# A change to a kernel

A Trainium2 kernel in raw Bass. Each change is traced through the code before it is run; then its result is given, and at the end why.

## The inputs

From the reference program:

~~~python
D_MODEL = 1024
BATCH = 1
SEQ = 256
DEPTH = 2
CHUNK = 64
Q_BLOCK = 128
HEAD_DIM = 64
N_HEADS_DIFF = 4
N_HEADS_SB = 4
N_HEADS_FOX = 4
DIFF_VDIM = 2 * HEAD_DIM
WIDTH_DIFF = N_HEADS_DIFF * DIFF_VDIM
WIDTH_SB = N_HEADS_SB * HEAD_DIM
WIDTH_FOX = N_HEADS_FOX * HEAD_DIM
N_BRANCH = 3
ROPE_THETA = 10000.0
N_EXPERTS = 8
TOP_K = 2
D_FF = 3584
ALPHA = (2 * DEPTH) ** 0.25
BETA = (8 * DEPTH) ** -0.25
N_DENSE = (DEPTH + 1) // 2
N_MOE = DEPTH // 2
SPLIT_SIZES = (
    N_HEADS_DIFF * 2 * HEAD_DIM,
    N_HEADS_DIFF * 2 * HEAD_DIM,
    WIDTH_DIFF,
    WIDTH_SB, WIDTH_SB, WIDTH_SB,
    WIDTH_FOX, WIDTH_FOX, WIDTH_FOX,
    N_HEADS_FOX,
    N_BRANCH * D_MODEL,
)
N_IN = sum(SPLIT_SIZES)
kernel_name = "hybrid_diff_stickbreak_fox_moe_deepnorm"
~~~

The reference program's inputs, by name, type and shape:

~~~text
x: float32 [1, 256, 1024]
ln_in_g: float32 [1024]
ln_in_b: float32 [1024]
w_in: float32 [2, 1024, 6148]
b_forget: float32 [2, 4]
lam_q1: float32 [2, 64]
lam_k1: float32 [2, 64]
lam_q2: float32 [2, 64]
lam_k2: float32 [2, 64]
diff_norm_g: float32 [2, 128]
w_up_diff: float32 [2, 512, 1024]
w_up_sb: float32 [2, 256, 1024]
w_up_fox: float32 [2, 256, 1024]
w_out: float32 [2, 1024, 1024]
ln_mix_g: float32 [2, 1024]
ln_mix_b: float32 [2, 1024]
ln_ffn_g: float32 [2, 1024]
ln_ffn_b: float32 [2, 1024]
w_gate_dense: float32 [1, 1024, 3584]
w_up_dense: float32 [1, 1024, 3584]
w_down_dense: float32 [1, 3584, 1024]
w_router: float32 [1, 1024, 8]
b_router: float32 [1, 8]
w_gate_moe: float32 [1, 8, 1024, 3584]
w_up_moe: float32 [1, 8, 1024, 3584]
w_down_moe: float32 [1, 8, 3584, 1024]
~~~

## The kernel

This version passes the check below. Parts that the changes do not touch are left out, as marked.

~~~python
import math
from collections import namedtuple
from contextlib import ExitStack
import numpy as np
import concourse.bass as bass
from concourse import mybir
F32 = mybir.dt.float32
F32R = mybir.dt.float32r
I32 = mybir.dt.int32
ALU = mybir.AluOpType
ACT = mybir.ActivationFunctionType
AX = mybir.AxisListType.X
P = 128
D = 1024
SEQ = 256
DEPTH = 2
TILES = SEQ // P
KT = D // P
CHUNK = 64
HD = 64
N_EXP = 8
D_FF = 3584
FC = D_FF // 512
# ... lines 24 to 29 stand in the diff
MIX_BASE = [0, MIX_UNITS + ITEM_UNITS]
DENSE_BASE = MIX_UNITS
MOE_BASE = 2 * MIX_UNITS + ITEM_UNITS
U_F, U_GATE, U_UP, U_OUT = 12, 14, 26, 32
SLOTS_A, SLOTS = 7, 16
FIRST_SLOTS = (10, 11, 2, 3, 4, 5, 8, 9, 12, 13, 16, 17, 20, 21, 6, 7, 0, 1, 14, 15, 18, 19)
IN_CAT, IN_UPPER, IN_ACT = 20, 21, 18
RING = tuple(slot for slot in FIRST_SLOTS if slot < SLOTS)
LOOP_SLOTS = 14
HRING, MOE_HRING = 4, 3
KIND = "SSBSSBSS"
POS_RANK = [0, 7, 1, 6, 5, 2, 4, 3]
FIRST_EXPERT = N_EXP - 1
CAP = {"B": 128, "S": 64}
SEQUENCE = [(kind, position) for position, kind in enumerate(KIND)]
STATIC_ITEMS = len(SEQUENCE) - 1
ITEM_AT = [MOE_BASE + ITEM_UNITS * i for i in range(len(SEQUENCE))]
LOOP_BASE = ITEM_AT[STATIC_ITEMS]
LEVELS = 3
OVER, PLACES = 5, LEVELS * N_EXP
POSITIONS = 8 + OVER
Groups = namedtuple("Groups", "width units gate up down")
WHOLE = Groups([1024, 1024, 1024, 512], [4, 4, 4, 2], [0, 8, 20, 32], [4, 12, 24, 34], [16, 28, 36, 40])
SMALL_MIX = 1920
RT = 824
GROUPS = [("diff", 1), ("sb", 1), ("fox", 1), ("diff", 0), ("sb", 0), ("fox", 0)]
BANK = [2, 2, 4, 2, 4, 2]
Q_BLK = {"diff": 0, "sb": 8, "fox": 12}
K_BLK = {"diff": 4, "sb": 10, "fox": 14}
CAT_OFF = {"diff": 0, "sb": 512, "fox": 768}
FREED_BY = [0, 1, 1, 2, 3, 4]
ROUNDS_BEFORE = [0, 2, 4, 6, 7, 8]
ROUNDS = 9
JOB = [(0, 0, 2), (0, 1, 3), (1, 0, 4), (1, 1, 5)]
HEADS_JOB = [(1, 0, 4), (1, 1, 5), (0, 0, 2), (0, 1, 4)]
MERGED_JOB = [(0, 0, 6), (1, 0, 7), (0, 1, 4), (1, 1, 5)]
LATE_JOB = [(0, 0, 4), (0, 1, 5), (1, 0, 6), (1, 1, 7)]
SCATTER_BANKS = (4, 5, 6, 7)
COLS = {}
N_CONST = 0
for _name, _n in (("ident", P), ("tri", TILES * SEQ), ("iota", P), ("iota64", P), ("iota8", N_EXP),
                  ("lower", N_EXP * N_EXP), ("tie", N_EXP), ("posrank", N_EXP), ("caps", PLACES), ("overj", OVER),
                  ("mfox", 256), ("mdiff", 256), ("msb", 256),
                  ("cos", TILES * HD), ("sin", TILES * HD), ("negsel", NF * P)):
    COLS[_name] = (N_CONST, N_CONST + _n)
    N_CONST += _n
PARAM_LOADS = 6
def mix_words(k):
    if U_F <= k < U_GATE:
        return 4 * NF
    return 1024 if U_UP <= k < U_OUT and (k - U_UP) % 3 else 2048
def constants():
    c = np.zeros((P, N_CONST), np.float32)
    def put(name, value):
        a, b = COLS[name]
        c[:, a:b] = np.broadcast_to(value, (P, b - a))
    p = np.arange(P)
    s = np.arange(SEQ)
    put("ident", np.eye(P))
    put("tri", np.concatenate([(p[:, None] + P * k <= s[None, :]) for k in range(TILES)], 1))
    put("iota", p[None, :] + 1)
    put("iota64", p[None, :] % 64 + 1)
    put("iota8", np.arange(N_EXP)[None, :])
    put("lower", np.tril(np.ones((N_EXP, N_EXP)), -1).reshape(1, -1))
    put("tie", np.array([1e6 if e == FIRST_EXPERT else 7.0 - e for e in range(N_EXP)])[None, :])
    put("posrank", np.array(POS_RANK)[None, :])
    put("caps", np.array([CAP[k] + CAP["S"] * i for i in range(LEVELS) for k in KIND])[None, :])
    put("overj", np.arange(OVER)[None, :])
    q, k = p[:, None] + P, np.arange(SEQ)[None, :]
    put("mfox", np.where(k <= q, 0.0, NEG))
    put("mdiff", np.where(k // CHUNK <= q // CHUNK, 0.0, NEG))
    put("msb", np.where(k < q, 0.0, NEG))
    half = HD // 2
    inv = (np.float32(10000.0) ** (-np.arange(half, dtype=np.float32) / np.float32(half))).astype(np.float32)
    ang = (s.astype(np.float32)[:, None] * inv[None, :]).astype(np.float32)
# ... lines 105 to 111 stand in the diff
    def put(k, w, r0, r1, c0, c1):
        part = w[:, r0:r1, c0:c1].reshape(DEPTH, -1, P, c1 - c0).transpose(0, 2, 1, 3)
        stream[:, k, :, 0:mix_words(k)] = part.reshape(DEPTH, P, -1)
    for hk in range(2):
        r = 512 * hk
        for cc in range(6):
            put(2 * cc + hk, w_in, r, r + 512, 512 * cc, 512 * cc + 512)
            put(U_GATE + 2 * cc + hk, w_in, r, r + 512, QKV + NF + 512 * cc, QKV + NF + 512 * cc + 512)
        put(U_F + hk, w_in, r, r + 512, QKV, QKV + NF)
        for cc in range(2):
            put(U_OUT + 2 * hk + cc, w_out, r, r + 512, 512 * cc, 512 * cc + 512)
    for cc in range(2):
        for b, w in enumerate((w_up_diff, w_up_sb, w_up_fox)):
            put(U_UP + 3 * cc + b, w, 0, w.shape[1], 512 * cc, 512 * cc + 512)
    return stream
def item_stream(w_gate, w_up, w_down):
    n = w_gate.shape[0]
    stream = np.empty((n, ITEM_UNITS, P, 2048), w_gate.dtype)
    for f in range(FC):
        k = 6 * f - 2 if f else 0
        for j, w in enumerate((w_gate, w_up)):
            part = w[0, :, 512 * f:512 * f + 512].reshape(2, 4, P, 512).transpose(0, 2, 1, 3)
            stream[0, k + 2 * j:k + 2 * j + 2] = part.reshape(2, P, 2048)
        k = 6 * f + 8 if f < FC - 1 else ITEM_UNITS - 2
        part = w_down[0, 512 * f:512 * f + 512, :].reshape(2, 2, P, D).transpose(0, 2, 1, 3)
        stream[0, k:k + 2] = part.reshape(2, P, 2048)
    w0 = 0
    for g in range(4):
        width, units = WHOLE.width[g], WHOLE.units[g]
        for k, w in ((WHOLE.gate[g], w_gate), (WHOLE.up[g], w_up)):
            part = w[1:, :, w0:w0 + width].reshape(n - 1, units, KT // units, P, width)
# ... lines 143 to 182 left out
def build(nc, x, consts, ln_in, w_mix, b_forget, lam_qk, diff_g,
          ln_mix, ln_ffn, w_router, b_router, w_item, out):
    with ExitStack() as ctx:
        cursor = [18 * 1024]
        def at(name, shape, dt, offset):
            return nc.alloc_sbuf_tensor_at(name, shape, dt, offset=offset)
        def size(shape):
            return (int(np.prod(shape[1:])) * 4 + 31) // 32 * 32
        def place(name, shape, dt=F32):
            offset = cursor[0]
            cursor[0] += size(shape)
            return at(name, shape, dt, offset)
        top = 229344 // 64 * 64
        ring_b_at = top - (SLOTS - SLOTS_A - 1) * 8192
        def place_in_b(slot):
            return 14 - slot + 2 * (slot % 2)
        def ring_at(slot):
            return ring_a_at + slot * 8192 if slot <= SLOTS_A else ring_b_at + place_in_b(slot) * 8192
        ring_a_at = cursor[0]
        cursor[0] += SLOTS_A * 8192
        raw_a = at("raw_a", [P, SLOTS_A + 1, 2048], F32, ring_a_at)
        lo_a = at("lo_a", [P, SLOTS_A + 1, 2048], F32R, ring_a_at)
        w_hi_at = cursor[0]
        w_hi = place("w_hi", [P, HRING, 2048], F32R)
        h = place("h", [P, TILES, D])
        act_at = cursor[0]
        act_hi = place("act_hi", [P, KT, SEQ], F32R)
        act_lo = place("act_lo", [P, KT, SEQ], F32R)
        cat_at = cursor[0]
        cat = place("cat", [P, TILES, D])
        small = place("small", [P, 64])
# ... lines 214 to 220 stand in the diff
        prob_even = place("prob_even", [P, 2048])
        prob_odd = place("prob_odd", [P, 1024])
        gates_at = top - 56 * 1024
        assert cursor[0] <= gates_at, cursor[0]
        cursor[0] = gates_at
        gates = place("gates", [P, TILES, 3, D])
        sb_tmp = place("sb_tmp", [P, 1024])
        wT = place("wT", [P, 2, 4, P])
        v_sb = place("v_sb", [P, TILES, D])
        qkT_at = cursor[0]
        qkT = place("qkT", [P, 16, SEQ])
        assert cursor[0] <= top, cursor[0]
        q_stage = at("q_stage", [P, 2, TILES, 512], F32, p_at)
        ln_gb = at("ln_gb", [P, 2, D], F32, p_at)
        hd_hi = at("hd_hi", [P, KT, SEQ], F32R, qkT_at)
        hd_lo = at("hd_lo", [P, KT, SEQ], F32R, qkT_at + KT * SEQ * 4)
        cursor[0] = gates_at
        d_sig = place("d_sig", [P, TILES, 512])
        d_hid = place("d_hid", [P, TILES, 512])
        dhid_hi = place("dhid_hi", [P, 2, TILES, 4, P], F32R)
        dhid_lo = place("dhid_lo", [P, 2, TILES, 4, P], F32R)
        assert cursor[0] <= gates_at + TILES * 3 * D * 4
        ln_gb_last = at("ln_gb_last", [P, 2, D], F32, ring_at(LAST_PARAMS))
        raw_x = at("raw_x", [P, 2, 2048], F32, w_hi_at + 2 * 8192)
        raw_upper = at("raw_upper", [P, 2048], F32, w_hi_at + 8192)
        raw_cat = at("raw_cat", [P, 2048], F32, cat_at)
        raw_act = at("raw_act", [P, 2, 2048], F32, act_at)
        raw_b = at("raw_b", [P, SLOTS - SLOTS_A - 1, 2048], F32, ring_b_at)
        lo_b = at("lo_b", [P, SLOTS - SLOTS_A - 1, 2048], F32R, ring_b_at)
        x_rt = at("x_rt", [P, KT, SEQ], F32, act_at)
        cursor[0] = act_at
# ... lines 252 to 255 left out
        cursor[0] = shared_at
        rt = place("rt", [P, RT])
        sig_at = cursor[0]
        sig = place("sig", [P, 1024])
        hid_at = cursor[0]
        hid = place("hid", [P, 1024])
        d_at = cursor[0]
        d_hi = place("d_hi", [P, D], F32R)
        d_lo = at("d_lo", [P, D], F32R, hid_at)
        d_end = at("d_end", [P, D], F32, d_at)
        hidT = at("hidT", [P, 6, P], F32, d_at)
        prod = at("prod", [P, 512], F32, sig_at + 512 * 4)
        scat = place("scat", [P, TILES, P], F32R)
        gath = place("gath", [P, TILES, P])
        x_small = at("x_small", [P, KT, 64], F32, cst_at + COLS["tri"][0] * 4)
        assert cursor[0] <= ring_b_at, (cursor[0], ring_b_at)
# ... lines 272 to 282 left out
        def raw_pair(slot):
            if slot >= SLOTS:
                return (raw_act if slot == IN_ACT else raw_x).rearrange("p a n -> p (a n)")
            both = raw_a[:, slot:slot + 2, :] if slot <= SLOTS_A else raw_b[:, place_in_b(slot):place_in_b(slot) + 2, :]
            return both.rearrange("p a n -> p (a n)")
        def w_lo(slot):
            return lo_a[:, slot, :] if slot <= SLOTS_A else lo_b[:, place_in_b(slot), :]
        def w_upper(g):
            return f_hi[:, F_PART[g], :] if g in F_PART else w_hi[:, HI_SLOT[g], :]
        def c(name):
            a, b = COLS[name]
            return cst[:, a:b]
        ident = c("ident")
        iota = c("iota")
        tri = c("tri").rearrange("p (k s) -> p k s", k=TILES)
        used, used_mix = [0], [0]
        sq = sb_tmp[:, 0:512]
        def scratch(n):
            a = used_mix[0]
            used_mix[0] += n
            return small_mix[:, a:a + n]
        def kept(n):
            a = used[0]
            used[0] += n
            return small[:, a:a + n]
        lamq = scratch(DEPTH * 4 * HD).rearrange("p (l m d) -> p l m d", l=DEPTH, m=4)
        diffg = scratch(P)
        bfc = scratch(DEPTH)[0:NF, :]
        diffg2 = scratch(DEPTH * P).rearrange("p (l f) -> p l f", l=DEPTH)
        lam_s = scratch(2)
        lam_e = scratch(2)
        lam = scratch(1)
# ... lines 315 to 320 stand in the diff
        psum_s = scratch(8)
        rsum = scratch(8)
        f_row = scratch(SEQ)[0:NF, :]
        assert used_mix[0] <= SMALL_MIX, used_mix[0]
        b_rt = kept(N_EXP)
        mv = kept(TILES * 2).rearrange("p (t m) -> p t m", t=TILES)
        bst = kept(TILES * 12).rearrange("p (t c m) -> p t c m", t=TILES, c=2)
        rv = kept(4)
        idle = kept(1)
        rr = kept(4)
        rn = kept(4)
        half_sums = kept(TILES * 2)
        minus_mean = kept(TILES)
        spread = kept(TILES)
        tiny = kept(1)
        assert used[0] <= 64, used[0]
        rused = [0]
        def route(n):
            a = rused[0]
            rused[0] += n
            return rt[:, a:a + n]
        def by_tile(n):
            return route(TILES * n).rearrange("p (t e) -> p t e", t=TILES)
        logits = by_tile(N_EXP)
        sel = by_tile(N_EXP)
        oh1 = by_tile(N_EXP)
        oh2 = by_tile(N_EXP)
        ahead = by_tile(N_EXP)
        dd = by_tile(1)
        ee = by_tile(1)
        w1 = by_tile(1)
        w2 = by_tile(1)
# ... lines 353 to 374 left out
        def sem(name):
            return ctx.enter_context(nc.semaphore(name))
        s_raw = [sem(f"raw_loaded_{s}") for s in range(SLOTS_A)]
        s_pair = [sem(f"pair_loaded_{s}") for s in range(SLOTS // 2 + 2)]
        s_in_cat = sem("unit_in_cat_loaded")
        s_in_upper = sem("unit_in_upper_loaded")
        s_last = [sem(f"block_{j}_of_last_unit_loaded") for j in range(2)]
        s_hi = sem("hi_split")
        s_lo = sem("lo_split")
        s_used = sem("unit_used")
        s_cst = sem("const_loaded")
        s_par = sem("params_loaded")
        s_x = [sem(f"x_loaded_{t}") for t in range(TILES)]
        s_id = sem("ident_loaded")
        s_gbf = sem("first_ln_params_loaded")
        s_gb = sem("ln_params_loaded")
        s_gbl = sem("last_ln_params_loaded")
        s_lnd = sem("ln_params_used")
        s_h = sem("h_ready")
        s_tp = sem("transposed")
        s_tph = sem("transposed_hi")
        s_tpl = sem("transposed_lo")
        s_y = sem("first_tile_summed")
        s_rv = sem("variance_ready")
        s_rr = sem("root_ready")
        s_mn = sem("mean_ready")
        s_sq = sem("squares_summed")
        s_idle = sem("one_ready")
        s_lam = sem("lambda_sums")
        s_lame = sem("lambda_exps")
        s_rope = sem("rope_done")
        s_qev = sem("qkv_copied")
        s_qt = sem("qk_transposed")
        s_qte = sem("qk_copied")
        s_fx = sem("forget_logit")
# ... lines 410 to 415 stand in the diff
        s_sbl = sem("sb_log_done")
        s_ei = sem("exp_input")
        s_ex = sem("exp_done")
        s_w = sem("weights_ready")
        s_wt = sem("weights_transposed")
        s_wte = sem("weights_copied")
        s_pv = sem("pv_done")
        s_pve = sem("pv_copied")
        s_rms = sem("rms_done")
        s_gl = sem("gate_logits_copied")
        s_sg = sem("gates_done")
        s_gm = sem("branches_gated")
        s_pch = sem("first_branches_added")
        s_half = sem("first_branches_of_right_half_added")
        s_mrg = sem("merged")
        s_dsig = sem("dense_sigmoid")
        s_dgs = sem("dense_silu")
        s_dhd = sem("dense_hidden")
        s_dtr = sem("dense_hidden_transposed")
        s_dth = sem("dense_hidden_hi")
        s_dtl = sem("dense_hidden_lo")
        s_rta = sem("router_tokens_copied_left")
        s_rtv = sem("router_tokens_copied_right")
        s_lg = sem("router_logits")
        s_rd = sem("router_gap")
        s_re = sem("router_exp")
        s_sel = sem("experts_selected")
        s_rk = sem("ranks_summed")
        s_tab = sem("items_listed")
        s_S = sem("gather_matrix")
        s_ga = sem("tokens_gathered")
# ... lines 447 to 483 left out
        class Item:
            def __init__(self, i, turn=None):
# ... lines 486 to 493 left out
                self.at = ITEM_AT[i]
            def unit(self, k):
                return self.at + k if self.turn is None else self.turn * ITEM_UNITS + (self.at + k)
            def split(self, k):
                return SPLIT_INDEX[self.at + k]
            def arrival(self, k):
                semaphore, n = arrival(self.at + k)
# ... lines 501 to 504 left out
            def hi_slot(self, k):
                return HI_SLOT[self.at + k]
            def hi_free(self, k):
                return HI_BEFORE[self.at + k] + 1
# ... lines 509 to 526 left out
        def scores_of(g):
            m, keys = groups_of(*GROUPS[g])
            half = m * keys // 2
# ... lines 530 to 540 left out
        def _(sp):
# ... lines 542 to 574 left out
            sp.dma_start(cst[:, P:N_CONST], consts[:, P:N_CONST]).then_inc(s_cst, 16)
# ... lines 576 to 622 left out
        def _(pool):
            pool.wait_ge(s_raw[3], 16)
            pool.dma_start(lamq, lam_qk.rearrange("(o l) m d -> o l m d", o=1).to_broadcast([P, DEPTH, 4, HD])).then_inc(s_par, 16)
# ... lines 626 to 642 left out
        def _(act):
            link_count = [0]
            def link(ins):
                link_count[0] += 1
                ins.then_inc(s_ach, 1)
                act.wait_ge(s_ach, link_count[0])
# ... lines 649 to 680 left out
            def mixer(l):
# ... lines 682 to 729 left out
                def exps_first(g):
                    kind, t = GROUPS[g]
                    m, keys = groups_of(kind, t)
                    if kind == "sb":
# ... lines 734 to 736 left out
                        buf = prob(g)[:, 0:m * keys]
# ... lines 738 to 740 left out
                def exps(g):
                    kind, t = GROUPS[g]
                    m, keys = groups_of(kind, t)
                    act.wait_ge(s_ei, l * 6 + (g + 1))
                    buf = prob(g)
                    if kind == "sb":
                        nc.scalar.activation(buf[:, 0:m * keys], sb_tmp[:, 0:m * keys], ACT.Exp).then_inc(s_ex, 1)
                        return
                    for j in range(m):
                        ins = nc.scalar.activation(buf[:, j * keys:(j + 1) * keys], buf[:, j * keys:(j + 1) * keys],
# ... lines 751 to 871 left out
            def item(it, before=None, split_from=0, residual=None):
                def splits(first, last, of=it):
                    for k in range(first, last + 1):
                        if of is None or not of.big:
                            return
                        slot = slot_of(of.at + k)
# ... lines 878 to 973 left out
        def _(dve):
            link_count = [0]
            def link(ins):
                link_count[0] += 1
                ins.then_inc(s_dch, 1)
                dve.wait_ge(s_dch, link_count[0])
            def split(g, n=2048):
                slot = slot_of(g)
                dve.wait_ge(s_hi, SPLIT_INDEX[g] + 1)
                nc.vector.tensor_tensor(w_lo(slot)[:, 0:n], raw(slot)[:, 0:n],
                                        w_upper(g)[:, 0:n].bitcast(F32), ALU.subtract).then_inc(s_lo, 1)
# ... lines 985 to 997 left out
            def normalise(src, t, gb):
# ... lines 999 to 1001 left out
                for cols in halves:
                    ins = nc.vector.scalar_tensor_tensor(h[:, t, cols], src[:, t, cols], mv[:, t, 0:1], gb[:, 0, cols],
                                                         ALU.subtract, ALU.mult)
# ... lines 1005 to 1073 left out
            def transposed_lo(job, hi, lo, steps=range(4), layout=JOB):
                for step in steps:
# ... lines 1076 to 1078 left out
                    nc.vector.tensor_tensor(lo[part], ps[:, bank, :].rearrange("p (k n) -> p k n", k=4),
                                            hi[part].bitcast(F32), ALU.subtract).then_inc(s_tpl, 1)
            def mixer(l):
# ... lines 1082 to 1084 left out
                def rope(cc):
                    dve.wait_ge(s_used, nb + (2 * cc + 2))
                    for t in range(TILES):
                        src = ps[:, 2 * cc + t, :].rearrange("p (m h d) -> p m h d", m=8, h=2)
                        dst = q_stage[:, cc, t, :].rearrange("p (m h d) -> p m h d", m=8, h=2)
                        swp = sb_tmp[:, 512 * (t % 2):512 * (t % 2) + 512].rearrange("p (m h d) -> p m h d", m=8, h=2)
                        def table(name, hh):
                            a = COLS[name][0] + HD * t + HD // 2 * hh
                            return cst[:, a:a + HD // 2].unsqueeze(1).to_broadcast([P, 8, HD // 2])
                        for hh in range(2):
                            nc.vector.tensor_tensor(dst[:, :, hh, :], src[:, :, hh, :], table("cos", hh), ALU.mult)
                            ins = nc.vector.tensor_tensor(swp[:, :, hh, :], src[:, :, 1 - hh, :], table("sin", hh), ALU.mult)
# ... lines 1097 to 1112 left out
                nc.vector.tensor_scalar(f_x, ps[0:NF, 6, 0:SEQ], bfc[:, l:l + 1], None, ALU.add).then_inc(s_fx, 1)
                dve.wait_ge(s_fln, l + 1)
                link(nc.vector.scalar_tensor_tensor(f_l, f_x, 0.0, f_l, ALU.min, ALU.subtract))
                nc.vector.tensor_tensor_scan(f_row, f_l, f_l, 0.0, ALU.add, ALU.min).then_inc(s_Fr, 1)
                dve.wait_ge(s_lame, l + 1)
                link(nc.vector.tensor_tensor(lam, lam_e[:, 0:1], lam_e[:, 1:2], ALU.subtract))
                link(nc.vector.tensor_scalar(neg_lam, lam, LAM_INIT[l], -1.0, ALU.add, ALU.mult))
                def group_first(g):
                    kind, t = GROUPS[g]
                    m, keys = groups_of(kind, t)
                    buf = prob(g)[:, 0:m * keys]
                    b3 = buf.rearrange("p (m k) -> p m k", m=m)
                    mask = c("m" + kind)[:, SEQ - keys:SEQ]
                    mask3 = mask.unsqueeze(1).to_broadcast([P, m, keys])
# ... lines 1127 to 1129 left out
                    def score(j):
                        pos = place_of(g, j)
                        o = pos % (m // 2) * keys
                        return z[:, pos // (m // 2), o:o + keys]
                    dve.wait_ge(s_sc, l * 6 + (g + 1))
                    if kind == "sb":
                        u = sb_tmp[:, 0:m * keys]
# ... lines 1137 to 1144 left out
                        ins = nc.vector.tensor_tensor(halves(u), z, halves(buf), ALU.subtract)
# ... lines 1146 to 1161 left out
                    link(nc.vector.tensor_reduce(negmax[:, 0:m], b3, AX, ALU.max, negate=True))
                    dve.sem_inc(s_ei, 1)
                def group_last(g):
                    kind, t = GROUPS[g]
                    m, keys = groups_of(kind, t)
                    if kind == "sb":
                        return
                    b3 = prob(g)[:, 0:m * keys].rearrange("p (m k) -> p m k", m=m)
                    dve.wait_ge(s_ex, l * 6 + (g + 1))
                    link(nc.vector.reciprocal(rsum[:, 0:m], psum_s[:, 0:m]))
                    if kind == "diff":
                        link(nc.vector.tensor_scalar(rsum[:, 4:8], rsum[:, 4:8], neg_lam, None, ALU.mult))
                    ins = nc.vector.tensor_tensor(b3, b3, rsum[:, 0:m].unsqueeze(2).to_broadcast([P, m, keys]), ALU.mult)
                    if kind == "diff":
                        link(ins)
                        ins = nc.vector.tensor_tensor(b3[:, 0:4, :], b3[:, 0:4, :], b3[:, 4:8, :], ALU.add)
                    ins.then_inc(s_w, 1)
                def rms(g, meanwhile=None):
                    t = GROUPS[g][1]
                    o = cat[:, t, 0:512]
                    o3 = o.rearrange("p (h v) -> p h v", h=4)
                    dve.wait_ge(s_pve, l * 6 + (g + 1))
                    link(nc.vector.tensor_tensor(sq, o, o, ALU.mult))
                    link(nc.vector.tensor_reduce(rv[:, 0:4], sq.rearrange("p (h v) -> p h v", h=4), AX, ALU.add))
                    nc.vector.tensor_scalar(rv[:, 0:4], rv[:, 0:4], 0.25 / P, 0.25e-6, ALU.mult, ALU.add).then_inc(s_rv, 1)
                    if meanwhile:
                        meanwhile()
                    refine(4, rn[:, 0:4])
                    link(nc.vector.tensor_tensor(o3, o3, rn[:, 0:4].unsqueeze(2).to_broadcast([P, 4, P]), ALU.mult))
                    nc.vector.tensor_tensor(o3, o3, diffg.unsqueeze(1).to_broadcast([P, 4, P]), ALU.mult).then_inc(s_rms, 1)
                split(nb + U_GATE + 3)
# ... lines 1193 to 1198 stand in the diff
                    group_first(g)
                    split(nb + U_GATE + 2 * g + 3, words(U_GATE + 2 * g + 3))
                    group_last(g)
                    if g == 4:
                        group_first(5)
                    split(nb + U_GATE + 2 * g + 4, words(U_GATE + 2 * g + 4))
                    if g == 2:
                        rms(0)
                split(nb + U_UP + 1, words(U_UP + 1))
                group_last(5)
                rms(3, lambda: transposed_lo(l * 4 + 1, hd_hi, hd_lo, (0, 1), HEADS_JOB))
                split(nb + U_UP + 2, words(U_UP + 2))
                transposed_lo(l * 4 + 1, hd_hi, hd_lo, (2, 3), HEADS_JOB)
                def gated(cc, b):
                    dve.wait_ge(s_used, nb + (U_UP + 3 * cc + b + 1))
                    for t in range(TILES):
                        dve.wait_ge(s_sg, l * 4 + (2 * cc + t + 1))
                        gate = gates[:, t, b, 512 * cc:512 * cc + 512]
                        ins = nc.vector.tensor_tensor(gate, gate, ps[:, 2 * b + t, :], ALU.mult)
                    ins.then_inc(s_gm, 1)
                for b in range(3):
                    split(nb + U_UP + b + 3, words(U_UP + b + 3))
                    gated(0, b)
                dve.wait_ge(s_gm, l * 6 + 3)
                for t in range(TILES):
                    dve.wait_ge(s_pch, l * 2 + (t + 1))
                    m = cat[:, t, 0:512]
                    nc.vector.tensor_tensor(m, m, gates[:, t, 2, 0:512], ALU.add).then_inc(s_mrg, 1)
                split(nb + U_OUT, words(U_OUT))
                gated(1, 0)
# ... lines 1229 to 1260 left out
            def dense():
# ... lines 1262 to 1273 left out
                def hidden_lo(f):
                    dve.wait_ge(s_dth, f + 1)
                    nc.vector.tensor_tensor(dhid_lo[:, f % 2].rearrange("p t b n -> p t (b n)"), ps[:, 2:4, :],
                                            dhid_hi[:, f % 2].rearrange("p t b n -> p t (b n)").bitcast(F32), ALU.subtract).then_inc(s_dtl, 1)
# ... lines 1278 to 1302 left out
            def copy_down_lo(it):
                for half in range(2):
                    cols = slice(512 * half, 512 * half + 512)
                    dve.wait_ge(s_dA, it.n * 2 + (half + 1))
                    nc.vector.tensor_tensor(d_lo[:, cols], ps[:, 4 + half, :], d_hi[:, cols].bitcast(F32), ALU.subtract).then_inc(s_dV, 1)
# ... lines 1308 to 1315 left out
            def tokens_lo(n, banks):
                for b in range(2):
                    dve.wait_ge(s_xh, n * 2 + (b + 1))
                    nc.vector.tensor_tensor(x_lo[:, 4 * b:4 * b + 4, :], ps[:, banks[b], :].rearrange("p (k n) -> p k n", k=4),
                                            x_hi[:, 4 * b:4 * b + 4, :].bitcast(F32), ALU.subtract).then_inc(s_xl, 1)
# ... lines 1321 to 1328 left out
            def item(it, before=None, split_from=0, lists=None):
                def splits(first, last, of=it):
                    for k in range(first, last + 1):
                        if of is None or not of.big:
                            return
                        slot = slot_of(of.at + k)
                        parts = WHOLE_UNIT if k else UNIT_PIECES
                        for piece, cols in enumerate(parts):
                            dve.wait_ge(s_hi, of.split(k) + 2 - len(parts) + piece)
                            nc.vector.tensor_tensor(w_lo(slot)[:, cols], raw(slot)[:, cols], w_hi[:, of.hi_slot(k), cols].bitcast(F32),
                                                    ALU.subtract).then_inc(s_lo, 1)
# ... lines 1340 to 1357 left out
                def hidden_lo(g):
                    if it.big:
                        n = it.of.width[g] // P
                        dve.wait_ge(s_th, it.n * 4 + (g + 1))
                        nc.vector.tensor_tensor(hid_lo[:, 0:n, :].rearrange("p b n -> p (b n)"),
                                                sums(6, n * P),
                                                hid_hi[:, 0:n, :].rearrange("p b n -> p (b n)").bitcast(F32), ALU.subtract).then_inc(s_tl, 1)
# ... lines 1365 to 1386 left out
                hidden_lo(0)
                dve.wait_ge(s_sT, it.n + 1)
                gather_matrix(column(item_rk, it.next_col()), it.x_big())
                if not it.big:
                    dve.wait_ge(s_sTe, it.n + 1)
                    nc.vector.memset(ps[64:128, 4, :], 0.0)
                    nc.vector.memset(ps[0:64, 5, :], 0.0).then_inc(s_zr, 1)
                splits_to(6)
                gate_silu(1)
                splits_to(7)
                if lists and lists[3]:
                    lists[3]()
                splits_to(8)
                hidden(1)
                splits_to(9)
                if lists and lists[4]:
                    lists[4]()
                splits_to(10)
                hidden_lo(1)
                splits_to(11)
                gate_silu(2)
                splits_to(12)
                hidden(2)
                splits_to(13)
                hidden_lo(2)
                splits_to(14)
                gate_silu(3)
                splits_to(15)
                hidden(3)
                splits_to(16)
                hidden_lo(3)
# ... lines 1418 to 1423 stand in the diff
                cols = slice(512 * piece, 512 * piece + 512)
                dve.wait_ge(s_hi, piece + 1)
                nc.vector.tensor_tensor(w_lo(slot_of(0))[:, cols], raw(slot_of(0))[:, cols],
                                        w_upper(0)[:, cols].bitcast(F32), ALU.subtract).then_inc(s_lo, 1)
            def first_normalise(t):
                halves = [slice(0, 512), slice(512, 1024)]
                for cols in halves:
                    ins = nc.vector.scalar_tensor_tensor(h[:, t, cols], h[:, t, cols], mv[:, t, 0:1], ln_gb[:, 0, cols],
                                                         ALU.subtract, ALU.mult)
                link(ins)
                for cols in halves:
                    nc.vector.scalar_tensor_tensor(h[:, t, cols], h[:, t, cols], rn[:, t:t + 1], ln_gb[:, 1, cols],
                                                   ALU.mult, ALU.add).then_inc(s_h, 1)
            for t in range(TILES):
                dve.wait_ge(s_x[t], 16)
                for b in range(2):
                    statistics(h, t, b)
                link(nc.vector.bn_aggr(mv[:, t, :], bst[:, t].rearrange("p c m -> p (c m)")))
            nc.vector.tensor_scalar(rv[:, 0:TILES], mv[:, :, 1], 1e-5, 0.25, ALU.add, ALU.mult).then_inc(s_rv, 1)
            refine(TILES, rn[:, 0:TILES])
            dve.wait_ge(s_gbf, 16)
            first_normalise(0)
            transposed_lo(0, act_hi, act_lo, (0,))
            first_split(0)
            first_split(1)
            transposed_lo(0, act_hi, act_lo, (1,))
            first_split(2)
            first_split(3)
            first_normalise(1)
            transposed_lo(0, act_hi, act_lo, (2,))
            split(1)
            transposed_lo(0, act_hi, act_lo, (3,))
            dve.wait_ge(s_h, norm_done(0, TILES - 1, 1))
            dve.sem_inc(s_lnd, 1)
            split(2)
            dve.wait_ge(s_cst, 16)
            mixer(0)
            dense()
            mixer(1)
            nc.vector.memset(tab, 0.0)
            nc.vector.tensor_copy(vals[:, 4, :], c("iota8"))
            e16 = [P, TILES, N_EXP]
            e88 = [P, N_EXP, N_EXP]
            e288 = [P, TILES, N_EXP, N_EXP]
            def wide(a):
                return a.to_broadcast(e16)
            dve.wait_ge(s_lg, 1)
            link(nc.vector.tensor_tensor(logits, ps[:, 0:TILES, 0:N_EXP], b_rt.unsqueeze(1).to_broadcast(e16), ALU.add))
            other, own = logits.unsqueeze(2).to_broadcast(e288), logits.unsqueeze(3).to_broadcast(e288)
            lower = c("lower").rearrange("p (a b) -> p a b", a=N_EXP).unsqueeze(1).to_broadcast(e288)
            nc.vector.tensor_tensor(pair_gt, other, own, ALU.is_gt)
            link(nc.vector.tensor_tensor(pair_eq, other, own, ALU.is_equal))
            link(nc.vector.tensor_tensor(pair_eq, pair_eq, lower, ALU.mult))
            link(nc.vector.tensor_tensor(pair_gt, pair_gt, pair_eq, ALU.add))
            link(nc.vector.tensor_reduce(ahead, pair_gt, AX, ALU.add))
            link(nc.vector.tensor_scalar(sel, ahead, 1.5, None, ALU.is_lt))
            dve.sem_inc(s_sel, 1)
            link(nc.vector.tensor_scalar(oh1, ahead, 0.0, None, ALU.is_equal))
            link(nc.vector.tensor_tensor(oh2, sel, oh1, ALU.subtract))
            link(nc.vector.tensor_tensor(ahead, oh2, oh1, ALU.subtract))
            link(nc.vector.tensor_tensor(ahead, ahead, logits, ALU.mult))
            nc.vector.tensor_reduce(dd.rearrange("p t e -> p (t e)"), ahead, AX, ALU.add).then_inc(s_rd, 1)
            dve.wait_ge(s_rk, 1)
            link(nc.vector.tensor_tensor(rkm, ps[:, 6, 0:TILES * N_EXP].rearrange("p (t e) -> p t e", t=TILES), sel, ALU.mult))
            gather_matrix(lambda t: rkm[:, t, FIRST_EXPERT:FIRST_EXPERT + 1], False)
            link(nc.vector.tensor_copy(cnt, ps[:, 7, 0:N_EXP]))
            def positions():
                link(nc.vector.scalar_tensor_tensor(key, cnt, 8.0, c("tie"), ALU.mult, ALU.add))
                pair = prod[:, 0:64].rearrange("p (a b) -> p a b", a=N_EXP)
# ... lines 1493 to 1523 left out
            def overflow():
# ... lines 1525 to 1528 left out
                nc.vector.tensor_tensor(halves[:, 0:2], item_rk[:, :, 0:N_EXP].unsqueeze(2).to_broadcast([P, 2, LEVELS, N_EXP]),
                                        caps.unsqueeze(1).to_broadcast([P, 2, LEVELS, N_EXP]), ALU.subtract)
                link(nc.vector.tensor_copy(halves[:, 2:5], tab[:, 2:5, 0:N_EXP].unsqueeze(2).to_broadcast([P, 3, LEVELS, N_EXP])))
                link(nc.vector.tensor_tensor_scan(inc, ov2, ov2, 0.0, ALU.add, ALU.max))
                link(nc.vector.tensor_tensor(exc, inc, ov2, ALU.subtract))
# ... lines 1534 to 1580 left out
        def _(pe):
            def product(dst, xh, xl, wh, wl, start, stop):
                nc.tensor.matmul(dst, xh, wh, start=start, stop=False)
                nc.tensor.matmul(dst, xh, wl, start=False, stop=False)
                return nc.tensor.matmul(dst, xl, wh, start=False, stop=stop)
# ... lines 1586 to 1648 left out
            def mixer(l):
# ... lines 1650 to 1659 left out
                def unit_pair(cc, parts_of):
                    g = nb + 2 * cc
                    pe.wait_ge(s_lo, SPLIT_INDEX[g + 1] + 1)
                    for c0, t, bank, o in parts_of:
                        for kt in range(KT):
                            wh, wl = parts(g + kt // 4)
                            a = kt % 4 * 512 + c0
                            dst = ps[:, bank, o:o + 256]
                            if t is None:
                                ins = product(dst, wh[:, a:a + P], wl[:, a:a + P], act_hi[:, kt, :], act_lo[:, kt, :],
                                              kt == 0, kt == KT - 1)
                            else:
                                ins = product(dst, act_hi[:, kt, t * P:t * P + P], act_lo[:, kt, t * P:t * P + P],
# ... lines 1673 to 1681 left out
                    if cc in (4, 5):
                        pe.wait_ge(s_qev, l * 4 + (cc - 3))
                    b = 2 * (cc % 2)
                    turned = [(P * k, None, b + k // 2, 256 * (k % 2)) for k in range(4)]
                    if 0 < cc < 3:
                        for hk in range(2):
                            unit(nb + 2 * cc + hk, (b, b + 1), range(4 * hk, 4 * hk + 4), 512, act_hi, act_lo, hk == 0, hk == 1)
                    elif cc == 3:
                        unit_pair(cc, turned)
                    elif cc == 4:
                        unit_pair(cc, [(0, t, b, 256 * t) for t in range(TILES)] + turned[2:])
                    elif cc == 5:
                        unit_pair(cc, turned[:2] + [(256, t, b + 1, 256 * t) for t in range(TILES)])
                    if cc in (1, 2):
                        qk_transposes(cc - 1)
                for hk in range(2):
                    g = nb + U_F + hk
                    pe.wait_ge(s_lo, SPLIT_INDEX[g] + 1)
                    wh, wl = parts(g)
                    for j in range(4):
                        kt = 4 * hk + j
                        ins = product(ps[0:NF, 6, 0:SEQ], wh[:, NF * j:NF * j + NF], wl[:, NF * j:NF * j + NF],
                                      act_hi[:, kt, :], act_lo[:, kt, :], kt == 0, kt == KT - 1)
                    ins.then_inc(s_used, 1)
                def scores(g):
                    kind, t = GROUPS[g]
                    m, keys = groups_of(kind, t)
                    if g == 0:
                        pe.wait_ge(s_qte, l * 2 + 2)
                        pe.wait_ge(s_qev, l * 4 + 4)
# ... lines 1712 to 1718 stand in the diff
                        o = pos % (m // 2) * keys
                        return z[:, pos // (m // 2), o:o + keys]
                    for blk in range(m // 2):
                        for j in (2 * blk, 2 * blk + 1):
                            r = HD * (j % 2)
                            q = qkT[r:r + HD, Q_BLK[kind] + blk, t * P:t * P + P]
                            k = qkT[r:r + HD, K_BLK[kind] + blk, 0:keys]
# ... lines 1726 to 1733 stand in the diff
                    m, keys = groups_of(kind, t)
                    buf = prob(g)
                    if kind == "sb":
                        pe.wait_ge(s_ex, l * 6 + (g + 1))
                    else:
                        pe.wait_ge(s_w, l * 4 + {0: 1, 2: 2, 3: 3, 5: 4}[g])
                    if g == 0:
                        pe.wait_ge(s_Fc, l + 1)
                    else:
                        pe.wait_ge(s_pve, l * 6 + (g if t else g - 1))
                    for r in range(t + 1):
                        for hh in range(4):
                            o = (hh if kind == "diff" else place_of(g, hh)) * keys + r * P
                            ins = nc.tensor.transpose(ps[:, turned_bank(g, r), hh * P:hh * P + P], buf[:, o:o + P], ident)
                        ins.then_inc(s_wt, 1)
                def heads(g):
                    kind, t = GROUPS[g]
                    pe.wait_ge(s_wte, l * ROUNDS + (ROUNDS_BEFORE[g] + t + 1))
                    width = P if kind == "diff" else HD
                    for hh in range(4):
                        for r in range(t + 1):
                            v0 = CAT_OFF[kind] + hh * width
                            ins = nc.tensor.matmul(ps[:, heads_bank(g), hh * width:(hh + 1) * width],
                                                   wT[:, turned_bank(g, r) - 6, hh, :],
                                                   v_sb[:, r, v0:v0 + width], start=(r == 0), stop=(r == t))
                    ins.then_inc(s_pv, 1)
                def gate_unit(g, hk):
                    unit(nb + U_GATE + 2 * g + hk, (0, 1), range(4 * hk, 4 * hk + 4), 512, act_hi, act_lo, hk == 0, hk == 1)
                pe.wait_ge(s_qev, l * 4 + 3)
                gate_unit(0, 0)
                scores(0)
                gate_unit(0, 1)
                pe.wait_ge(s_Fr, l + 1)
                for t in range(TILES):
                    ins = nc.tensor.transpose(ps[:, 7, NF * t:NF * t + NF], f_row[:, t * P:t * P + P], ident[0:NF, 0:NF])
# ... lines 1769 to 1913 left out
            def item(it, before=None):
                def project(g, first, bank, second_half=None):
                    units, width = it.of.units[g], it.of.width[g]
                    n, cols = KT // units, min(512, width)
                    for u in range(units):
# ... lines 1919 to 1921 left out
                        slot = slot_of(it.at + k)
# ... lines 1923 to 1948 left out
                def down(g, units=None):
# ... lines 1950 to 1955 left out
                    for u in units or range(it.of.units[g]):
                        k = it.of.down[g] + u
                        slot = slot_of(it.at + k)
# ... lines 1959 to 2063 left out
def kernel(**inputs):
# ... lines 2065 to 2069 left out
    sent = {
# ... lines 2071 to 2075 left out
        "lam_qk": _np.stack([a["lam_q1"], a["lam_k1"], a["lam_q2"], a["lam_k2"]], axis=1),
        "diff_g": a["diff_norm_g"],
        "ln_mix": _np.stack([a["ln_mix_g"], a["ln_mix_b"]], axis=1),
        "ln_ffn": _np.stack([a["ln_ffn_g"], a["ln_ffn_b"]], axis=1),
# ... lines 2080 to 2091 left out
    args.append(nc.dram_tensor("out_h", (1, SEQ, D), F32, kind="ExternalOutput").ap())
# ... lines 2093 to 2095 left out
~~~

## The check

Each version is built for the chip and then run in the instruction-level simulator with its race detector on. The run must end, and the outputs must be finite and agree with the reference within bounds. A version can fail by a data race, a semaphore race, a deadlock, NaN or inf, wrong values, a read of memory that it has not written, or a refusal by the build. The simulator fills memory that was never written with NaN and refuses most reads of bytes that still belong to an earlier tile.

## Change 1, to the kernel above

~~~diff
--- before.py
+++ after.py
@@ -24,6 +24,7 @@
 ALPHA = (2 * DEPTH) ** 0.25
 QKV = 3072
 NF = 4
+LO_ROW = 32
 NEG = -1e30
 LAM_INIT = [0.8 - 0.6 * math.exp(-0.3 * l) for l in range(DEPTH)]
 MIX_UNITS, ITEM_UNITS = 36, 42
@@ -105,7 +106,8 @@
     cos, sin = np.cos(ang), np.sin(ang)
     put("cos", np.concatenate([np.tile(cos[P * t:P * t + P], (1, 2)) for t in range(TILES)], 1))
     put("sin", np.concatenate([np.concatenate([-sin[P * t:P * t + P], sin[P * t:P * t + P]], 1) for t in range(TILES)], 1))
-    put("negsel", np.repeat(-np.eye(P, NF), P, axis=1))
+    both = np.eye(P, NF) + np.eye(P, NF, -LO_ROW)
+    put("negsel", np.repeat(-both, P, axis=1))
     return c
 def mixer_stream(w_in, w_up_diff, w_up_sb, w_up_fox, w_out):
     stream = np.zeros((DEPTH, MIX_UNITS, P, 2048), w_in.dtype)
@@ -214,7 +216,9 @@
         f_hi = place("f_hi", [P, 2, 4 * NF], F32R)
         cst_at = cursor[0]
         cst = place("cst", [P, N_CONST])
+        negsel = at("cst_r", [P, N_CONST], F32R, cst_at)[:, COLS["negsel"][0]:COLS["negsel"][1]]
         shared_at = (cst_at + COLS["mfox"][0] * 4 + 31) // 32 * 32
+        small_mix_at = cursor[0]
         small_mix = place("small_mix", [P, SMALL_MIX])
         p_at = cursor[0]
         ln_at = p_at
@@ -315,6 +319,7 @@
         lprod = scratch(2 * HD).rearrange("p (m d) -> p m d", m=2)
         neg_lam = scratch(1)
         f_x = scratch(SEQ)[0:NF, :]
+        f_pair = at("small_mix_r", [P, SMALL_MIX], F32R, small_mix_at)[:, used_mix[0]:used_mix[0] + SEQ]
         f_l = scratch(SEQ)[0:NF, :]
         f_col = scratch(8).rearrange("p (t m) -> p t m", t=TILES)
         negmax = scratch(8)
@@ -410,6 +415,7 @@
         s_fln = sem("forget_softplus")
         s_F = sem("forget_sums_turned")
         s_Fr = sem("forget_sums")
+        s_Fp = sem("forget_sums_in_parts")
         s_Fc = sem("forget_col_copied")
         s_sc = sem("scores_done")
         s_scr = sem("scores_read")
@@ -1193,6 +1199,8 @@
                 group_first(0)
                 dve.wait_ge(s_F, l + 1)
                 nc.vector.tensor_copy(f_col, ps[:, 7, 0:TILES * NF].rearrange("p (t f) -> p t f", t=TILES)).then_inc(s_Fc, 1)
+                link(nc.vector.tensor_copy(f_pair[0:NF, :], f_row))
+                nc.vector.tensor_tensor(f_pair[LO_ROW:LO_ROW + NF, :], f_row, f_pair[0:NF, :].bitcast(F32), ALU.subtract).then_inc(s_Fp, 1)
                 group_last(0)
                 split(nb + U_GATE + 4)
                 for g in range(1, 5):
@@ -1418,6 +1426,7 @@
                 if it.x_big():
                     tokens_lo(it.n + 1, it.next_banks())
                     splits(0, 2, it.next_split())
+            nc.vector.memset(f_pair[0:2 * LO_ROW, :].bitcast(F32), 0.0)
             nc.vector.memset(tiny, 0.25e-5)
             nc.vector.memset(idle, 1.0).then_inc(s_idle, 1)
             def first_split(piece):
@@ -1712,7 +1721,7 @@
                     else:
                         pe.wait_ge(s_scr, l * 6 + FREED_BY[g])
                     if kind == "fox" and g == 2:
-                        pe.wait_ge(s_Fr, l + 1)
+                        pe.wait_ge(s_Fp, l + 1)
                     z = scores_of(g)
                     def dst(j):
                         pos = place_of(g, j)
@@ -1726,8 +1735,8 @@
                             ins = nc.tensor.matmul(dst(j), q, k, start=True, stop=kind != "fox")
                         if kind == "fox":
                             for j in (2 * blk, 2 * blk + 1):
-                                a = COLS["negsel"][0] + j * P
-                                ins = nc.tensor.matmul(dst(j), cst[0:NF, a:a + P], f_row[:, 0:keys], start=False, stop=True)
+                                ins = nc.tensor.matmul(dst(j), negsel[0:LO_ROW + NF, j * P:j * P + P], f_pair[0:LO_ROW + NF, 0:keys],
+                                                       start=False, stop=True)
                     ins.then_inc(s_sc, 1)
                 def turn_weights(g):
                     kind, t = GROUPS[g]
~~~

### Trace

1. The diff, hunk by hunk.
- `LO_ROW = 32`: new constant.
- `negsel` constant: -1 in rows 0..3 and also in rows 32..35, per head.
- `negsel`: an F32R alias `cst_r` over `cst`; `small_mix_at` recorded.
- `f_pair`: an F32R alias `small_mix_r` over `small_mix`, 256 columns from `used_mix[0]`, no space reserved.
- New semaphore `s_Fp`.
- DVE mixer: a copy `f_row` to `f_pair[0:4]`, then a subtraction into `f_pair[32:36]` incrementing `s_Fp`.
- DVE start: memset of `f_pair[0:64]` through an F32 view.
- PE `scores(2)`: waits on `s_Fp` in place of `s_Fr`.
- PE fox bias matmul: operands `negsel[0:36, ...]` and `f_pair[0:36, 0:keys]`, both F32R.

2. The constant. `np.eye(P, NF, -32)` has ones where column = row - 32, so at (32+j, j). `np.repeat(..., P, axis=1)` gives shape [128, 512], equal to `NF * P`. Block j holds -1 in rows j and 32+j. The product over 36 rows is -(hi_j + lo_j), plus 0 times the rows 4..31 of `f_pair`. With lo = `f_row` - hi the sum restores -`f_row[j]`. The values -1 and 0 are exact in a shorter format, so the arithmetic closes provided rows 4..31 are finite.

3. Where does `f_pair` lie? The scratch counter runs: `lamq` 512, `diffg` 128 (640), `bfc` 2 (642), `diffg2` 256 (898), `lam_s` 900, `lam_e` 902, `lam` 903, `lprod` 128 (1031), `neg_lam` 1032, `f_x` 256 (1288). `f_pair` is taken without advancing the counter, so it spans columns 1288..1543, and `f_l = scratch(SEQ)[0:NF, :]` takes the same columns. `f_pair[0:4]` is therefore `f_l`, byte for byte. The total stays at 1544 + 8 + 8 + 8 + 8 + 256 = 1832, under 1920. `f_row` is at 1576..1831, disjoint from `f_pair`.

4. Is `f_l` dead when the copy overwrites it? Its last reader is `tensor_tensor_scan(f_row, f_l, f_l, ...).then_inc(s_Fr, 1)`. PE runs `pe.wait_ge(s_Fr, l + 1)` before the transposes of `f_row` into bank 7. DVE runs `dve.wait_ge(s_F, l + 1)` before the new copy. The increment of `s_F` is in lines left out after those transposes; its name and DVE's read of `ps[:, 7, ...]` place it there. That chain, scan to `s_Fr` to PE to `s_F` to DVE, orders both the write over `f_l` and the read of `f_row` after the scan. PE's transposes and the new copy both only read `f_row`, in SBUF.

5. The two new DVE instructions against each other. The subtraction reads `f_pair[0:4]`, which the copy writes. The Trainium skill, VectorE: DVE Perf Modes, warns that a same-engine read after write needs a semaphore; `link(...)` supplies it. Both SBUF inputs start at partition 0, so the back end's equal-start check on inputs holds and the instruction is not of the kind with inputs in different quadrants. The output starts at partition 32, a quadrant start, with 4 partitions. That page names inputs alone for the refusal. The neighbours, the `f_col` copy (columns 1544..1551) and `group_last(0)` (`rsum`, `psum_s`, `prob`), touch other bytes.

6. The memset. It covers partitions 0..63, columns 1288..1543. It has no increment of its own, but it precedes `memset(idle, 1.0).then_inc(s_idle, 1)` on the Vector queue. Later accesses: ACT's write of `f_l`, DVE's writes, PE's read of rows 4..31. ACT's write of `f_l` is left out; it takes `f_x`, published by `s_fx`, which DVE increments in `mixer(0)` after many `link` waits on instructions queued behind the memset. The DVE operand page describes the queue as in-order, and those waits close the edge. PE's read follows `s_Fp`, later still. The Pool parameter loads into `small_mix` go to `lamq` (0..511), and by name to `bfc` and `diffg2`, all below column 898.

7. Do the zeros survive to layer 1? `rt`, `sig`, `hid` and `d_hi` are placed from `shared_at` and run over `small_mix`: the tail of `cst` from `mfox` is 768 + 256 + 512 = 1536 words, `rt` takes 824, `sig` the next 1024, `hid` the next. They belong to the routing code that follows `mixer(1)` on DVE. The dense buffers sit at `gates_at`. `f_l` is only used on rows 0..3. Rows 4..31 are zero in both layers, and 0 × 0 brings no NaN.

8. `s_Fp` by hand. One increment per layer: 1 after layer 0, 2 after layer 1. PE waits for 1, then 2, at g = 2. Group 5, also fox, has no wait of its own and is issued behind it on the PE queue. Can it deadlock? The increment needs `group_first(0)` (`s_sc` ≥ 6l + 1, from `scores(0)`) and `s_F`. PE issues `scores(0)` and the `f_row` transposes before `scores(2)` can come, since the printed order is `scores(0)`, `gate_unit(0, 1)`, transposes. `turn_weights(0)` already waits on `s_Fc`, incremented two instructions earlier. No cycle forms. The dropped `s_Fr` wait guarded PE's matmul read of `f_row`, which is gone.

9. Across layers: ACT rewrites `f_l` in layer 1 after PE read `f_pair[0:4]` in layer 0's group 5. DVE waited `s_sc` ≥ 6 in `group_first(5)`, and layer 1's `s_fx` comes later on DVE, so ACT's write follows. The same wait covers DVE's rewrite of rows 32..35.

10. The matmul. Both operands start at partition 0 with 36 rows, stationary 128 columns, moving `keys` ≤ 256. It accumulates with `start=False` onto the `start=True` q·k product. For each blk both starts are issued before both bias matmuls; whether j = 2·blk and 2·blk + 1 share a bank depends on `place_of`, which is left out. The output still spans 128 partitions and the same columns, so the written-bits the bias matmul meets are untouched by this diff. The row tile grows from 32 to 64 rows, still at row 0. The odd head's q·k uses rows 64..127, and its relation to the bias matmul in the same bank is that of a different row tile both before and after.

11. Who writes the new names? `cst_r` has no writer under that name: the bytes arrive by `sp.dma_start(cst[:, P:N_CONST], ...)` as F32, and PE's order after `s_cst` comes through DVE's `dve.wait_ge(s_cst, 16)` and `s_Fp`. The bytes are written. Rows 4..31 of `f_pair` are written through `.bitcast(F32)`, and rows 0..3 are written alternately under `small_mix` and `small_mix_r`. Whether the build demands that an F32R matmul operand come from a rounding F32R write, or whether the simulator charges aliased bytes to the other name, the Trainium skill does not say. The DMA page does treat a float32r destination as a cast, which makes these two operands the open point.

12. Weighing. The printed lines show no unordered access, no bad semaphore count and no unwritten row. The riskiest new access is PE's read of `f_pair`, which shares bytes with `f_l`; `pe.wait_ge(s_Fp, l + 1)` closes it, with the memset supplying rows 4..31. The remaining risk is a refusal over the F32R views of F32-written bytes, which no printed line decides. The forecast is a pass, with a refusal by the build next.

Verdict before the run: it passes the check (chance of passing: 62 in 100).

### Result

The version read memory that it had not written, or went out of bounds.

~~~text
RuntimeError: Attempt to read data for sbuf tensor cst_r_59 (id: 16) accessed memory that's potentially conflicting with
  - cst_58 (line 190, 
~~~

## Trying a fix

The message refuses a read of `cst_r_59` (id 16) because its bytes may conflict with `cst_58`. Line 190 goes with `cst_58` and is the `return nc.alloc_sbuf_tensor_at(...)` inside `at`; the list is cut after it. Step 11 left exactly this open. The change places `cst_r` at `cst_at`, and the new fox matmul reads `negsel[0:LO_ROW + NF, ...]` under that name, but the `sp.dma_start` writes these bytes only as `cst`. The alias line and its new reader set the fault off. A repair can write the constants under the name that PE reads, before `s_Fp`. An in-place DVE copy does this and also supplies a rounding F32R write, which a bitcast of `cst` would not. `f_pair` needs no such repair: memset, copy and subtraction write all 36 rows under its own name.

~~~diff
--- before.py
+++ after.py
@@ -1467,4 +1467,5 @@
             split(2)
             dve.wait_ge(s_cst, 16)
+            link(nc.vector.tensor_copy(negsel, c("negsel")))
             mixer(0)
             dense()
~~~

The copy follows `s_cst`, keeps -1 and 0 exactly, and hands the `negsel` bytes to `cst_r`. `link` completes it before `s_Fp`, which PE awaits, and its count rises with the call. No space is added, and both layers read the bytes before routing overlays them. The in-place change of name follows the pattern of `raw` and `w_lo`. The risk left is a refusal of `f_pair`, whose rows 0 to 3 alternate with `f_l`, or a left-out reader of these columns. Chance of passing: 82 in 100.

The patched version failed with a data race.

~~~text
PsumBankConflict: PSUM bank conflict (core 0): PE WRITE(ps) and the earlier PE WRITE(ps) both use PSUM bank 5, partitions 0-31, and nothing orders them: the earlier instruction is PE instruction #636 and engine PE is only synchronized with PE instructions through #576. PSUM collision: two Tensor Engine matmuls from different row tiles (stationary operands at SBUF partitions 64 and 0, tiling mode 64x128) write the same PSUM bank quadrant (partitions 0-127 and 0-127) without ordering. The PE array runs different row tiles of one tiling mode concurrently; on trn2 this is NRT error 1004 (PSUM_COLLISION) at 4 or more fp32 columns per matmul and silently wrong sums at 1-2 columns. Order the two with a semaphore wait, or put them on different banks. (neuron-cc's scheduler fences such pairs, in a pass concourse does not run; Tile serializes the accesses to each PSUM bank.)
[cut]
~~~

### A second try, on top of the first

The refusal over `cst_r_59` is gone; a second fault that it hid now shows. In PSUM bank 5, PE instruction #636 is unordered before another PE write, with PE synchronized through #576. The stationary operands start at partitions 64 and 0 in mode 64x128. `BANK[2]` is 4, so bank 5 is likely the odd heads' half of `scores(2)`. The odd head's q·k has `r` = 64 and 64 rows. Its bias matmul had 4 rows, another tiling mode; `LO_ROW = 32` gave it 36, so it runs as 64x128 at row 0 and shares the mode. Step 10 took this relation for unchanged. A repair has to leave that mode. With `LO_ROW` at 64 the operand has 68 rows and needs the full array. A separate low part on rows 0 to 3 would need 256 columns, and 1832 + 256 exceeds `SMALL_MIX`.

~~~diff
--- before.py
+++ after.py
@@ -25,5 +25,5 @@
 QKV = 3072
 NF = 4
-LO_ROW = 32
+LO_ROW = 64
 NEG = -1e30
 LAM_INIT = [0.8 - 0.6 * math.exp(-0.3 * l) for l in range(DEPTH)]
~~~

The constant, the low part, the memset and both operand slices follow `LO_ROW`. The low part lands on rows 64 to 67, the memset covers rows 0 to 127, and rows 4 to 63 stay zero. A 68-row bias matmul spans the array, so it is no 64x128 row tile beside the odd head's. Both groups 2 and 5 are covered, with no new count or space. The risk left is a later fault in the left-out lines, such as an F32R restriction or the bounds. Chance of passing: 85 in 100.

The patched version passed the check.

The run confirms that the in-place copy and `LO_ROW = 64` together pass; it was not on a chip. The copy satisfies the ownership rule without changing a value, and the row change cures the collision, giving up the 64-row tile for the bias matmul. No run tested the copy's `link` alone. Two sentences of the tries say too much. "A repair has to leave that mode" is too strict: the message also offers a semaphore wait between the two matmuls, or different banks. "A separate low part on rows 0 to 3 would need 256 columns" is no reason against it: they need not be new columns, since `f_x` has no printed reader left by then. "Likely" marks `place_of` as left out.

## Why change 1 failed

Two rules decide the case. The first is the simulator's, shown by its message: SBUF bytes belong to the tensor that last wrote them, and most reads through another tensor are refused. Before the change PE read `cst[0:NF, a:a + P]`, the name that was written. By the code, the bytes are loaded and ordered through `s_cst` and `s_Fp`, so a chip would likely read -1 and 0. Whether the float32r operand needs a rounding write is not run.

The second is a rule of the chip, hidden until the first fault was gone. The Trainium skill, PSUM — Partial Sum Buffer, says that two TensorE writes from different row tiles of one tiling mode into one bank and quadrant collide, with error 1004 or silently wrong sums. Queue order does not keep them apart. Before the change, the 4-row bias matmul ran in a 32-row mode beside the odd head's 64-row q·k, so the two did not share a mode.

The trace in hindsight. Step 11 reached the first place and let it go: "`cst_r` has no writer under that name", then "The bytes are written." It left open whether the simulator charges bytes to the other name, though the check's own description, that most reads of bytes still belonging to an earlier tile are refused, applied directly. The F32R overlays `lo_a` and `lo_b` have a printed writer under their own name. Step 12 then named `f_pair` as the riskiest access and ranked a build refusal next; the build accepted the version.

Step 10 held the second fault. It computed that "the row tile grows from 32 to 64 rows", then called the relation to the odd head's q·k the same before and after. The rows differ both times, but after the change the mode is shared. Step 12's "The printed lines show no unordered access" fails with it: nothing orders these two PE writes.

Step 11's second doubt, `f_pair` sharing bytes with `f_l`, remains in the patched version, where the memset and the two DVE writes go through `f_pair` itself, and it passed. The column sums of step 3 (1288, 1576, 1832) recount correctly.

To carry over. When a change adds a second tensor with `at(...)` over existing SBUF bytes, for example to retype them as F32R, check that the last write of those bytes before each read goes through the name that is read. A load under the old name does not count for a read under the new one in the simulator. When a change alters a matmul's row count, round it up to 32, 64 or 128 and look for a neighbour that writes the same PSUM bank and quadrant, with the same tiling mode at another row tile, and with no semaphore wait between the two.
